# A change to a kernel

A Trainium2 kernel in Tile. Each change is traced through the code before it is run; then its result is given, and at the end why.

## The inputs

From the reference program:

~~~python
D_MODEL = 1024
BATCH = 1
SEQ = 1024
DEPTH = 2
GRID_W = 64
CTX_LEN = 256
D_FF = 4 * D_MODEL
EPS = 1e-6
N_EVEN = (DEPTH + 1) // 2
N_ODD = DEPTH // 2
MLSTM_HEADS = 6
MLSTM_DH = 128
D_A = MLSTM_HEADS * MLSTM_DH
D_B = D_MODEL - D_A
FNET_GROUPS = 4
FNET_GC = D_B // FNET_GROUPS
MLSTM_CHUNK = 64
QK_CONV_W = 3
EVEN_IN = 4 * D_A + 4 * MLSTM_HEADS + D_B
DIFF_HEADS = 6
DIFF_DH = 64
DIFF_DV = 2 * DIFF_DH
D_C = DIFF_HEADS * DIFF_DV
D_D = D_MODEL - D_C
CONV_W = 31
ODD_IN = 3 * D_C + 2 * D_D
Q_BLOCK = 128
ROPE_BASE = 10000.0
kernel_name = "hybrid_mlstm_fnet_diffattn_conformer_dit"
_first_inputs = setup_inputs
_narrow_inputs = setup_inputs
~~~

The reference program's inputs, by name, type and shape:

~~~text
x: float32 [1, 1024, 1024]
c: float32 [1, 1024]
ctx: float32 [1, 256, 1024]
c_ctx: float32 [1024]
w_mod: float32 [2, 1024, 6144]
b_mod: float32 [2, 6144]
g_norm: float32 [2, 2, 1024]
w_in_even: float32 [1, 1024, 3352]
b_gate: float32 [1, 24]
w_qk_conv: float32 [1, 3, 1536]
g_mlstm_head: float32 [1, 768]
w_out_even: float32 [1, 1024, 1024]
w_in_odd: float32 [1, 1024, 2816]
lam_p: float32 [1, 4, 64]
g_subln: float32 [1, 128]
w_dw: float32 [1, 31, 256]
g_conv_ln: float32 [1, 256]
b_conv_ln: float32 [1, 256]
w_out_odd: float32 [1, 1024, 1024]
w_ff1: float32 [2, 1024, 4096]
w_ff2: float32 [2, 4096, 1024]
g_final: float32 [1024]
~~~

## The kernel

This version passes the check below. Parts that the changes do not touch are left out, as marked.

~~~python
import math
from contextlib import ExitStack, nullcontext
import numpy as np
import concourse.bass as bass
from concourse import mybir
from concourse.masks import make_identity
F32 = mybir.dt.float32
F32R = mybir.dt.float32r
AF = mybir.ActivationFunctionType
ALU = mybir.AluOpType
PSUM = bass.MemoryType.PSUM
DRAM = bass.MemoryType.DRAM
ADD, SUB, MUL, MAX, MIN = ALU.add, ALU.subtract, ALU.mult, ALU.max, ALU.min
P = 128
D = 1024
KT = D // P
T_LAT, T_CTX = 1024, 256
NTOK = T_LAT + T_CTX
NCH = NTOK // P
EPS = 1e-6
TBS = [(0, 512), (512, 512), (1024, 256)]
HB = 3
V_C, V_CC, V_GN, V_BM, V_CONV, V_GH, V_GS, V_DW, V_LNG, V_LNB, V_GF = (
    0, 8, 16, 48, 144, 180, 186, 187, 249, 251, 253)
NVEC = 261
def body(tc, A, out):
    with ExitStack() as es:
        trunk(tc, es, A, out)
def flat(t):
    return t.rearrange("p a b c -> p (a b c)")
def trunk(tc, es, A, out):
    nc = tc.nc
    act, dve, pool, pe, sp = nc.scalar, nc.vector, nc.gpsimd, nc.tensor, nc.sync
    cst = es.enter_context(tc.tile_pool(name="cst", bufs=1))
    wp = es.enter_context(tc.tile_pool(name="wp", bufs=1))
    ap_ = es.enter_context(tc.tile_pool(name="acts", bufs=1))
    psa = es.enter_context(tc.tile_pool(name="psa", bufs=3, space=PSUM))
    psb_stack = es.enter_context(ExitStack())
    cur = {"psb": psb_stack.enter_context(tc.tile_pool(name="psb", bufs=4, space=PSUM))}
    dram = es.enter_context(tc.tile_pool(name="dram", bufs=1, space=DRAM))
    def f(ap):
        return ap.bitcast(F32)
    ident = cst.tile([P, P], F32, name="ident")
    make_identity(nc, ident)
    ones = cst.tile([P, P], F32, name="ones")
    nc.any.memset(ones, 1.0)
    oneD = cst.tile([P, 1], F32, name="oneD")
    nc.any.memset(oneD, 1.0 / D)
    vec = cst.tile([P, NVEC], F32, name="vec")
    sp.dma_start(vec, A["vec"])
    def col(i):
        return vec[:, i:i + 1]
    def acc(w=512):
        t = psa.tile([P, 512], F32, tag="acc", name="acc")
        return t[:, :w]
    def aux(name="aux"):
        return cur["psb"].tile([P, 512], F32, tag="aux", name=name)
    def lone():
        return cur["psb"].tile([P, 512], F32, tag="lone", bufs=1, name="lone")
    def wstage(src, shape):
        st = wp.tile([P, 1024], F32, tag="st", bufs=3, name="st")
        n = int(np.prod(shape))
        v = st[:, :n]
        if len(shape) == 2:
            v = v.rearrange("p (a b) -> p a b", b=shape[1])
        sp.dma_start(v, src)
        return v
    nsplit = [0]
    def wsplit(v, shape, pl=None, tag="wa", bufs=3):
        pl = pl or wp
        n = int(np.prod(shape))
        hi = pl.tile([P, 1024], F32R, tag=tag + "h", bufs=bufs, name=tag + "h")[:, :n]
        lo = pl.tile([P, 1024], F32R, tag=tag + "l", bufs=bufs, name=tag + "l")[:, :n]
        if len(shape) == 2:
            hi = hi.rearrange("p (a b) -> p a b", b=shape[1])
            lo = lo.rearrange("p (a b) -> p a b", b=shape[1])
        act.copy(hi, v)
        dve.tensor_sub(lo, v, f(hi))
        return hi, lo
    def wload(src, shape, pl=None, tag="wa", bufs=3):
        return wsplit(wstage(src, shape), shape, pl, tag, bufs)
    def actpair(tb, pl=None, pre="a", bufs=(32, 16)):
        pl = pl or ap_
        w = TBS[tb][1]
        t, b = (pre + "5", bufs[0]) if w == 512 else (pre + "2", bufs[1])
        hi = pl.tile([P, w], F32R, tag=t, bufs=b, name=t)
        lo = pl.tile([P, w], F32R, tag=t, bufs=b, name=t)
        return hi, lo
    def mm3(ps, lhs, rhs, first, last):
        (lh, ll), (rh, rl) = lhs, rhs
        pe.matmul(ps, lh, rh, start=first, stop=False)
        pe.matmul(ps, lh, rl, start=False, stop=False)
        pe.matmul(ps, ll, rh, start=False, stop=last)
    def proj(ps, w, h, order=range(KT)):
        for n, k in enumerate(order):
            mm3(ps, (w[0][:, k, :], w[1][:, k, :]), h[k], n == 0, n == KT - 1)
    sT = cst.tile([P, KT, 32], F32, name="sT")
    nc.any.memset(sT, 0.0)
    th = cst.tile([P, 16], F32, name="th")
    act.activation(th, vec[:, V_C:V_C + 16], AF.Tanh, scale=0.5)
    cs_ = cst.tile([P, 16], F32, name="cs_")
    dve.scalar_tensor_tensor(cs_, th, 1.0, vec[:, V_C:V_C + 16], ADD, MUL)
    dve.tensor_scalar(sT[:, :, 0], cs_[:, 0:8], 0.5, None, MUL)
    dve.tensor_scalar(sT[:, :, 1], cs_[:, 8:16], 0.5, None, MUL)
    mod = cst.tile([P, 2, 6, 8, 2], F32, name="mod")
    def mod_steps(l, ch, st_fn, nt=8):
        ps = lone()
        for t0 in range(0, 8, nt):
            for k in range(KT):
                st = st_fn(A["w_mod"][l, k, :, ch, t0 * P:(t0 + nt) * P])
                v = st.rearrange("p (t j i) -> p t j i", j=4, i=32)
                for j in range(4):
                    pe.matmul(ps[32 * j:32 * j + 32, t0 * 32:(t0 + nt) * 32], sT[:, k, :], v[:, :, j, :],
                              start=(k == 0), stop=(k == KT - 1), tile_position=(0, 32 * j))
                if k < KT - 1 or t0 + nt < 8:
                    yield
        mt = cst.tile([P, 256], F32, tag="mt", bufs=1, name="mt")
        dve.transpose(mt, ps[:, 0:256])
        b = vec[:, V_BM + (l * 6 + ch) * 8:V_BM + (l * 6 + ch) * 8 + 8]
        for s in range(2):
            dve.tensor_add(mod[:, l, ch, :, s], mt[:, s:256:32], b)
        yield
    def mod_chunk(l, ch, st_fn):
        for _ in mod_steps(l, ch, st_fn):
            pass
    AB = cst.tile([P, 4, 8, 2], F32, name="AB")
    def mod_affine(l, n):
        g = vec[:, V_GN + (2 * l + n) * 8:V_GN + (2 * l + n) * 8 + 8]
        for s in range(2):
            dve.scalar_tensor_tensor(AB[:, 2 * l + n, :, s], mod[:, l, 3 * n + 1, :, s], 1.0, g, ADD, MUL)
    def sq_acc(tmp, x, k, tot):
        w = x.shape[-1]
        if k == 0:
            act.activation(tot[:, :w], x, AF.Square)
        else:
            s = tmp()
            act.activation(s[:, :w], x, AF.Square)
            dve.tensor_add(tot[:, :w], tot[:, :w], s[:, :w])
    nhalf = cst.tile([P, 4], F32, name="nhalf")
    nc.any.memset(nhalf, -0.5)
    def rstd_of(tot, w, scale_col, aux=aux):
        n = w // P
        pr = aux()
        for j in range(n):
            pe.matmul(pr[:, j:j + 1], tot[:, j * P:(j + 1) * P], scale_col, start=True, stop=True)
        r4 = cst.tile([P, 4], F32, tag="r4", bufs=2, name="r4")
        dve.tensor_scalar(r4[:, :n], pr[:, :n], EPS, None, ADD)
        q4 = cst.tile([P, 4], F32, tag="q4", bufs=2, name="q4")
        pool.tensor_tensor(q4[:, :n], r4[:, :n], nhalf[:, :n], ALU.pow)
        dg = cst.tile([P, 4, P], F32, tag="dg", bufs=1, name="dg")
        for j in range(n):
            dve.tensor_scalar(dg[:, j, :], ident, q4[:, j:j + 1], None, MUL)
        pe.matmul(pr[:, :w], ones, dg[:, :n, :], start=True, stop=True)
        return pr
    def norm_apply(tmp, x, r, l, n, k, s, tb):
        w = x.shape[-1]
        t = tmp()[:, :w]
        b = mod[:, l, 3 * n, k, s:s + 1]
        dve.scalar_tensor_tensor(t, x, AB[:, 2 * l + n, k, s:s + 1], r[:, :w], MUL, MUL)
        hi, lo = actpair(tb)
        act.activation(hi, t, AF.Identity, bias=b)
        dve.scalar_tensor_tensor(lo, t, b, f(hi), ADD, SUB)
        return hi, lo
    hT = {}
    with tc.tile_pool(name="start", bufs=1) as p0, tc.tile_pool(name="startw", bufs=1) as p0w:
        xs = {(k, tb): p0.tile([P, TBS[tb][1]], F32, name=f"x{k}_{tb}") for tb in (0, 1, 2) for k in range(KT)}
        def tmp():
            return p0.tile([P, 512], F32, tag="tmp", bufs=8, name="tmp")
        def st0(src):
            t = p0w.tile([P, 1024], F32, tag="wm", bufs=6, name="wm")
            sp.dma_start(t, src)
            return t
        def load_xs(tb):
            o, w = TBS[tb]
            for k in range(KT):
                sp.dma_start(xs[k, tb], A["xT"][:, k, o:o + w])
        load_xs(0)
        mod_chunk(0, 1, st0)
        wgf = [wload(A["w_gf"][:, a:b, :], (b - a, 280)) for a, b in ((0, 3), (3, 6), (6, 8))]
        mod_chunk(0, 0, st0)
        load_xs(1)
        load_xs(2)
        mod_affine(0, 0)
        for tb in (0, 1, 2):
            o, w = TBS[tb]
            tot = p0.tile([P, 512], F32, tag="tot", bufs=2, name="tot")
            for k in range(KT):
                sq_acc(tmp, xs[k, tb], k, tot)
            r = rstd_of(tot, w, oneD)
            for k in range(KT):
                hT[k, tb] = norm_apply(tmp, xs[k, tb], r, 0, 0, k, 1 if tb == 2 else 0, tb)
    rb = dram.tile([3, NCH, 2, 2, 2, P], F32, name="rb")
    dc = dram.tile([12, NCH], F32, name="dc")
    hraw = dram.tile([6, P, NTOK], F32, name="hraw")
    og = dram.tile([6, P, NTOK], F32, name="og")
    yf = dram.tile([2, P, NTOK], F32, name="yf")
    csw = cst.tile([P, 3, NCH, 12], F32, name="csw")
    decb = cst.tile([P, 12, NCH], F32, name="decb")
    cwh = cst.tile([P, 36], F32, name="cwh")
    dve.tensor_scalar(cwh, vec[:, V_CONV:V_CONV + 36], 0.5, None, MUL)
    ghh = cst.tile([P, 6], F32, name="ghh")
    dve.tensor_scalar(ghh, vec[:, V_GH:V_GH + 6], 0.5, None, MUL)
    def tok(c):
        tb, off = (c // 4, c % 4 * P) if c < 8 else (2, (c - 8) * P)
        return tb, off
    QS = P ** -0.5
    with ExitStack() as em, ExitStack() as eg:
        pm = em.enter_context(tc.tile_pool(name="mixa", bufs=1, reuse_waits="tile"))
        pf4 = eg.enter_context(tc.tile_pool(name="four", bufs=1, side="right", reuse_waits="tile"))
        pg = eg.enter_context(tc.tile_pool(name="gate", bufs=1, reuse_waits="tile"))
        G = pf4.tile([P, NCH, 24], F32, name="G")
        chd = pg.tile([P, 2, P], F32, name="chd")
        sp.dma_start(chd, A["chd"])
        bg = pf4.tile([P, 24], F32, name="bg")
        sp.dma_start(bg, A["b_gate"].partition_broadcast(P))
        fh = pf4.tile([P, NCH, 256], F32R, name="fh")
        fl = pf4.tile([P, NCH, 256], F32R, name="fl")
        for c in range(NCH):
            tb, off = tok(c)
            ps = acc(280)
            for k in range(KT):
                w = wgf[k // 3]
# ... lines 223 to 228 left out
        LI = pg.tile([P, NCH, 64], F32, name="LI")
        LF = pg.tile([P, NCH, 64], F32, name="LF")
# ... lines 231 to 236 left out
        def g12(name):
            return pg.tile([P, NCH, 2, 6], F32, name=name)
# ... lines 239 to 252 left out
        def rows(name):
            return pg.tile([64, NTOK], F32, name=name)
        RI, RF, M, F_ = rows("RI"), rows("RF"), rows("M"), rows("F_")
        for src, dst in ((LI, RI), (LF, RF)):
# ... lines 257 to 262 left out
        def rv(t, a, b):
            return t[32:64, b - 1::-1] if a == 0 else t[32:64, b - 1:a - 1:-1]
        def scan(o, d0, d1, init, op0, op1):
            dve.tensor_tensor_scan(o, d0, d1, init, op0, op1)
# ... lines 267 to 274 left out
        mn, mp, fl_, dcy = (pg.tile([64, NCH], F32, name=n) for n in ("mn", "mp", "fl_", "dcy"))
# ... lines 276 to 286 left out
        dve.tensor_sub(fl_, fl_, mn)
        def ch(t):
            return t.rearrange("p (c t) -> p c t", t=P)
        def columns(q, src):
            for c0 in (0, 8):
                n = min(8, NCH - c0)
                ps = aux("pst")
                for c in range(c0, c0 + n):
                    pe.transpose(ps[:, (c - c0) * 64:(c - c0 + 1) * 64], src[:, c * P:(c + 1) * P],
                                 ident[0:64, 0:64])
                v = ps[:, :n * 64].rearrange("p (c d x) -> p c d x", d=2, x=32)
                dve.tensor_copy(csw[:, q, c0:c0 + n, :].rearrange("p c (d x) -> p c d x", d=2),
                                v[:, :, :, 0:6])
        def to_rb(kind, t):
            for d in range(2):
                for g in range(3):
                    a = 32 * d + 2 * g
                    sp.dma_start(rb[g, :, kind, d].rearrange("c h t -> h c t"), ch(t)[a:a + 2])
# ... lines 305 to 313 left out
        for q, src in ((2, M), (0, RI), (1, RF)):
# ... lines 315 to 318 left out
        def qk_tile(dst, h, hh, wcol):
            w = wload(A["w_qk0"][wcol], (KT, P))
            u = pm.tile([P, NTOK + 4], F32, tag="u", bufs=1, name="u")
# ... lines 322 to 328 left out
            for tb, (o, n) in enumerate(TBS):
                b = o if tb < 2 else o + 2
                y = pm.tile([P, 512], F32, tag="cy", bufs=2, name="cy")[:, :n]
                t = pm.tile([P, 512], F32, tag="ct", bufs=2, name="ct")[:, :n]
# ... lines 333 to 338 left out
        def qk_proj(g, which):
            t = {}
            for tb, (o, n) in enumerate(TBS):
                tg, b = ("qk5", 6) if n == 512 else ("qk2", 3)
                t[tb] = pm.tile([P, 2, n], F32, tag=tg, bufs=b, name=tg)
            for hh in range(2):
                qk_tile(t, 2 * g + hh, hh, 6 * which + 2 * g + hh)
            return t
        k0 = qk_proj(0, 1)
# ... lines 348 to 355 left out
        def chan(zs, W, o0):
            n = W // 2
            for m in range(2):
                z0, y1 = (pm.tile([P, 512], F32, tag="ct", bufs=2, name="ct") for _ in range(2))
                z1, y0 = (pm.tile([P, 512], F32, tag="cy", bufs=2, name="cy") for _ in range(2))
# ... lines 361 to 376 left out
        for m in range(2):
            for k in range(2):
                mm3(zc[m][:, :256], (fh[:, 8 + k, m * P:(m + 1) * P], fl[:, 8 + k, m * P:(m + 1) * P]),
                    (th_[:, k, :], tl_[:, k, :]), k == 0, k == 1)
        chan([(z[:, 0:P], z[:, P:256]) for z in zc], T_CTX, T_LAT)
        eg.close()
        pb = em.enter_context(tc.tile_pool(name="mixb", bufs=1, reuse_waits="tile"))
        def v_proj0(g):
            v = {}
            wv = [wload(A["w_v0"][g][:, a:a + 4, :], (4, 256)) for a in (0, 4)]
            for c in (9, 8, 7, 6, 5, 4, 3, 2, 1, 0):
                tb, off = tok(c)
                ps = acc(256)
                for kk in range(KT):
                    w = wv[kk // 4]
                    mm3(ps, tuple(t[:, off:off + P] for t in hT[kk, tb]),
                        (w[0][:, kk % 4, :], w[1][:, kk % 4, :]), kk == 0, kk == KT - 1)
                v[c] = pb.tile([P, 2, P + 1], F32, tag="v", bufs=13, name="v")
                nc.any.memset(v[c][:, :, P:P + 1], 1.0)
                act.copy(v[c][:, :, 0:P], ps.rearrange("p (h d) -> p h d", d=P))
            return v
        def pv3(t):
            return t[:, 0:2 * (P + 1)].rearrange("p (h d) -> p h d", d=P + 1)
        def stm(src):
            t = pb.tile([P, 512], F32, tag="stm", bufs=2, name="stm")
            sp.dma_start(t, src)
            return t
        def all_mods():
            for l, c in [(0, 2), (0, 4), (0, 3), (0, 5)] + [(1, c) for c in (1, 0, 2, 4, 3, 5)]:
                yield from mod_steps(l, c, stm, 4)
        mods = all_mods()
        def mods_on(n):
            for _ in range(n):
                next(mods, None)
        def st_update(g, c, d, k, v, old):
            tb, off = tok(c)
            pk = aux("pk")
            kw = pb.tile([P, 2, P], F32, tag="kw", bufs=2, name="kw")
            for hh in range(2):
                pe.transpose(pk[:, hh * P:(hh + 1) * P], k[tb][:, hh, off:off + P], ident)
            for hh in range(2):
                j = 6 * d + 2 * g + hh
                act.activation(kw[:, hh, :], pk[:, hh * P:(hh + 1) * P], AF.Copy, scale=csw[:, 1, c, j:j + 1])
            pu = aux("pu")
            for hh in range(2):
                pe.matmul(pv3(pu)[:, hh, :], kw[:, hh, :], v[c][:, hh, :], start=True, stop=True)
            new = pb.tile([P, 2, P + 1], F32, tag="c" + "fb"[d], bufs=(3, 10)[d], name="c" + "fb"[d])
            if old is None:
                act.copy(new, pv3(pu))
            else:
                for hh in range(2):
                    j = 6 * d + 2 * g + hh
                    dve.scalar_tensor_tensor(new[:, hh, :], old[:, hh, :], decb[:, j, c:c + 1], pv3(pu)[:, hh, :],
                                             MUL, ADD)
            return new
        def mlstm(g, q, k, v):
# ... lines 433 to 441 left out
            for c in order_f:
                tb, off = tok(c)
                bc = pb.tile([P, 2, 2, 2, P], F32, tag="bc", bufs=2, name="bc")
                sp.dma_start(bc, rb[g, c].partition_broadcast(P))
                E = pb.tile([P, 2, 2, P], F32, tag="E", bufs=2, name="E")
# ... lines 447 to 458 left out
                qs = pb.tile([P, 2, 2, P], F32, tag="qs", bufs=2, name="qs")
# ... lines 460 to 475 left out
                dd = pb.tile([P, 2, 2], F32, tag="dd", bufs=2, name="dd")
# ... lines 477 to 480 left out
                ht = pb.tile([P, 2, P], F32, tag="ht", bufs=2, name="ht")
                jk = pb.tile([P, P], F32, tag="jk", bufs=1, name="jk")
                ss = pb.tile([P, 2], F32, tag="ss", bufs=2, name="ss")
# ... lines 484 to 489 left out
                rs = pb.tile([P, 2], F32, tag="rs", bufs=2, name="rs")
                pool.tensor_tensor(rs, ss, nhalf[:, 0:2], ALU.pow)
                ph = aux("ph")
                ho = pb.tile([P, 2, P], F32, tag="ho", bufs=2, name="ho")
                for hh in range(2):
                    dve.tensor_scalar(ht[:, hh, :], ht[:, hh, :], rs[:, hh:hh + 1], None, MUL)
                    pe.transpose(ph[:, hh * P:(hh + 1) * P], ht[:, hh, :], ident)
                    act.activation(ho[:, hh, :], ph[:, hh * P:(hh + 1) * P], AF.Copy,
                                   scale=ghh[:, 2 * g + hh:2 * g + hh + 1])
                mods_on(3)
                sp.dma_start(hraw[2 * g:2 * g + 2, :, c * P:(c + 1) * P].rearrange("h p t -> p h t"), ho)
        def o_tile(w, h, tb):
            o, n = TBS[tb]
            ps = acc(n)
            proj(ps, w, [hT[k, tb] for k in range(KT)])
            t = pm.tile([P, 512], F32, tag="ct", bufs=2, name="ct")[:, :n]
            act.activation(t, ps, AF.Tanh, scale=0.5)
            sp.dma_start(og[h, :, o:o + n], t)
        qk = (q0, k0)
        for g in range(3):
            v = v_proj0(g)
            mlstm(g, *qk, v)
            if g < 2:
                k0 = qk_proj(g + 1, 1)
                qk = (qk_proj(g + 1, 0), k0)
        mods_on(160)
        mod_affine(0, 1)
        mod_affine(1, 0)
        mod_affine(1, 1)
        for h in range(3):
            w = wload(A["w_o0"][h], (KT, P))
            for tb in (0, 1, 2):
                o_tile(w, h, tb)
        wo = [wload(A["w_o0"][h], (KT, P)) for h in (3, 4, 5)]
        for tb in (0, 1, 2):
            for h in (3, 4, 5):
                o_tile(wo[h - 3], h, tb)
    def strm(tb):
        return 1 if tb == 2 else 0
    class Res:
        def __init__(self, l, tmp):
            self.l, self.tmp, self.x, self.tot, self.bank = l, tmp, {}, {}, lone
        def update(self, ps, ch, fo, tb, norm, seg=None):
            xt, s = self.x[fo, tb], strm(tb)
            if seg:
                xt = xt[:, seg[1]:seg[1] + seg[2]]
            with tc.high_priority():
                dve.scalar_tensor_tensor(xt, ps, mod[:, self.l, ch, fo, s:s + 1], xt, MUL, ADD)
            if norm:
                key = seg or tb
                if fo == 0:
                    self.tot[key] = self.tmp()
                with tc.high_priority() if seg else nullcontext():
                    sq_acc(self.tmp, xt, fo, self.tot[key])
        def out_mm(self, w, cat, fo, tb, order):
            ps = acc(TBS[tb][1])
            proj(ps, w, [cat[k, tb] for k in range(KT)], order)
            self.update(ps, 2, fo, tb, True)
        def norm2(self, tb):
            r = rstd_of(self.tot[tb], TBS[tb][1], oneD, self.bank)
            return lambda: {(k, tb): norm_apply(self.tmp, self.x[k, tb], r, self.l, 1, k, strm(tb), tb) for k in range(KT)}
    def mlp(res, pf, pw, p2, tbs, h2, segs, finish, pre, lead):
        l = res.l
        nh = A["ff1"].shape[1]
        first = nh % HB or HB
        blocks = [list(range(first))] + [list(range(b, b + HB)) for b in range(first, nh, HB)]
        def load(hd, w1, w2):
            if hd not in w1:
                w1[hd] = wload(A["ff1"][l, hd], (KT, P))
            if hd not in w2:
                w2[hd] = wload(A["ff2"][l, hd], (1024,), pw, "wb")
        def up(w1, tb):
            n = TBS[tb][1]
            ps = acc(n)
            proj(ps, w1, [h2[k, tb] for k in range(KT)])
            r = pf.tile([P, 512], F32, tag="s5", bufs=13, name="s5")[:, :n]
            act.activation(r, ps, AF.Relu)
            act.activation(r, r, AF.Square)
            hi, lo = actpair(tb, p2 if tb == 2 else pf, "s", (13, 6))
            act.copy(hi, r)
            dve.tensor_sub(lo, r, f(hi))
            return hi, lo
        def down(blk, w2, s, fo, seg, norm):
            tb, a, n = seg
            ps = aux("ff2")[:, :n]
            for j, hd in enumerate(blk):
                mm3(ps, tuple(t[:, fo * P:(fo + 1) * P] for t in w2[hd]), tuple(t[:, a:a + n] for t in s[hd, tb]),
                    j == 0, j == len(blk) - 1)
            res.update(ps, 5, fo, tb, norm, seg if norm else None)
        def ups(blk, w1, w2, s, tb):
            for hd in blk:
                load(hd, w1, w2)
                s[hd, tb] = up(w1[hd], tb)
        torder = list(dict.fromkeys(g[0] for g in segs))
        w1, w2, s = {}, {}, {}
        for i, tb in enumerate(torder):
            for bi, blk in enumerate(blocks[:lead]):
                if lead > 1:
                    w1, w2, s = {}, {}, {}
                ups(blk, w1, w2, s, tb)
                if bi == 0 and i + 1 < len(torder):
                    pre[torder[i + 1]]()
                for fo in range(KT):
                    down(blk, w2, s, fo, (tb, 0, TBS[tb][1]), False)
        for blk in blocks[lead:-1]:
            w1, w2, s = {}, {}, {}
            for hd in blk:
                load(hd, w1, w2)
                for tb in tbs:
                    s[hd, tb] = up(w1[hd], tb)
            for fo in range(KT):
                for tb in tbs:
                    down(blk, w2, s, fo, (tb, 0, TBS[tb][1]), False)
        blk, late = blocks[-1], []
        w1, w2, s = {}, {}, {}
        two = len(torder) == 2
        ups(blk, w1, w2, s, torder[0])
        for i, tb in enumerate(torder):
            if i + 1 < len(torder):
                ups(blk[:1] if two else blk, w1, w2, s, torder[i + 1])
            elif two:
                ups(blk[1:], w1, w2, s, tb)
            for fn in late:
                fn()
            late = []
            for seg in segs:
                if seg[0] == tb:
                    for fo in range(KT):
                        down(blk, w2, s, fo, seg, True)
                        if fo == 3:
                            for fn in late:
                                fn()
                            late = []
                    late = [finish(seg, rstd_of(res.tot[seg], seg[2], oneD, acc if two and seg == segs[-1] else lone))]
        for fn in late:
            fn()
    def split_act(t, tb):
        hi, lo = actpair(tb)
        act.copy(hi, t)
        dve.tensor_sub(lo, t, f(hi))
        return hi, lo
    def cat0(k, tb):
        o, w = TBS[tb]
        st = wp.tile([P, 1024], F32, tag="st", bufs=3, name="st")
        a = st[:, :w]
        if k < 6:
            b = st[:, 512:512 + w]
            sp.dma_start(a, hraw[k, :, o:o + w])
            sp.dma_start(b, og[k, :, o:o + w])
            dve.scalar_tensor_tensor(a, b, 1.0, a, ADD, MUL)
        else:
            sp.dma_start(a, yf[k - 6, :, o:o + w])
        return split_act(a, tb)
    xd = dram.tile([P, KT, T_LAT], F32, name="xd")
    h1 = {}
    with ExitStack() as ef:
        pfw, pfx, pf, pfy = (ef.enter_context(tc.tile_pool(name=n, bufs=1, reuse_waits="tile"))
                             for n in ("ffw0", "ffx0", "ff0", "ffy0"))
        def tmp():
            return pf.tile([P, 512], F32, tag="s5", bufs=13, name="s5")
        res = Res(0, tmp)
        cat = {}
        order = (6, 7, 0, 1, 2, 3, 4, 5)
        ws = [wload(A["w_out0"][fo], (KT, P)) for fo in range(2)]
        for tb in (0, 1, 2):
            for k in order:
                cat[k, tb] = cat0(k, tb)
        for tb in (0, 1, 2):
            o, w = TBS[tb]
            for k in range(KT):
                tg, b = ("x5", 8) if tb < 2 else ("x2", 4)
                res.x[k, tb] = (pfx if tb == 1 or tb == 2 and k < 4 else pfy).tile([P, w], F32, tag=tg, bufs=b, name=tg)
        for fo in range(5):
            w = ws[fo] if fo < 2 else wload(A["w_out0"][fo], (KT, P))
            for tb in (0, 1, 2):
                o, n = TBS[tb]
                for k in range(fo * 2, min(8, fo * 2 + 2)):
                    sp.dma_start(res.x[k, tb], A["xT"][:, k, o:o + n])
                res.out_mm(w, cat, fo, tb, order)
        wl = [wload(A["w_out0"][fo], (KT, P), pfw, "wb") for fo in range(5, 8)]
        h2, late = {}, {}
        for tb in (0, 2, 1):
            for fo in range(5, 8):
                res.out_mm(wl[fo - 5], cat, fo, tb, order)
            if tb == 2:
                h2.update(late[0]())
            late[tb] = res.norm2(tb)
        pre = {tb: lambda tb=tb: h2.update(late[tb]()) for tb in (1, 2)}
        def fin0(seg, r):
            tb, o, w = seg[0], *TBS[seg[0]]
            def apply():
                for k in range(KT):
                    if tb < 2:
                        sp.dma_start(xd[:, k, o:o + w], res.x[k, tb])
                    h1[k, tb] = norm_apply(tmp, res.x[k, tb], r, 1, 0, k, strm(tb), tb)
            return apply
        mlp(res, pf, pfw, pfy, (0, 1, 2), h2, [(tb, 0, TBS[tb][1]) for tb in (0, 2, 1)], fin0, pre, 1)
    lam_init = 0.8 - 0.6 * math.exp(-0.3 * 1)
    ha = dram.tile([6, P, T_LAT], F32, name="ha")
    yd = dram.tile([2, P, T_LAT], F32, name="yd")
    qd = dram.tile([3, 4, 2, 2, 32, T_LAT], F32R, name="qd")
    kd = dram.tile([3, 4, 2, 2, 32, NTOK], F32R, name="kd")
    e1, er = ExitStack(), ExitStack()
    pv = e1.enter_context(tc.tile_pool(name="val1", bufs=1, reuse_waits="tile"))
    pm = e1.enter_context(tc.tile_pool(name="mix1", bufs=1, reuse_waits="tile"))
    pc = er.enter_context(tc.tile_pool(name="proj1", bufs=1, side="right", reuse_waits="tile"))
    psb_stack.close()
    psb2 = e1.enter_context(tc.tile_pool(name="psb2", bufs=2, space=PSUM, reuse_waits="tile"))
    cur["psb"] = psb2
    pss = e1.enter_context(tc.tile_pool(name="pss", bufs=3, space=PSUM, reuse_waits="tile"))
    dwh = pv.tile([P, 62], F32, name="dwh")
    dve.tensor_scalar(dwh, vec[:, V_DW:V_DW + 62], 0.5, None, MUL)
    lnh = pv.tile([P, 4], F32, name="lnh")
    dve.tensor_scalar(lnh, vec[:, V_LNG:V_LNG + 4], 0.5, None, MUL)
    gsl = pv.tile([P, 1], F32, name="gsl")
    dve.tensor_scalar(gsl, col(V_GS), 1.0 - lam_init, None, MUL)
    one256 = pv.tile([P, P], F32, name="one256")
    nc.any.memset(one256, 1.0 / 256)
    lp = pv.tile([P, 4, 64], F32, name="lp")
    sp.dma_start(lp, A["lam_p"].partition_broadcast(P))
    lq = pv.tile([P, 2, 64], F32, name="lq")
    dve.tensor_mul(lq[:, 0, :], lp[:, 0, :], lp[:, 1, :])
    dve.tensor_mul(lq[:, 1, :], lp[:, 2, :], lp[:, 3, :])
    ls = pv.tile([P, 2], F32, name="ls")
    dve.tensor_reduce(ls, lq, mybir.AxisListType.X, ADD)
    act.activation(ls, ls, AF.Exp)
    nlam = pv.tile([P, 1], F32, name="nlam")
    dve.tensor_sub(nlam, ls[:, 1:2], ls[:, 0:1])
    dve.tensor_scalar(nlam, nlam, -lam_init, None, ADD)
    def hk(tb):
        return [h1[k, tb] for k in range(KT)]
    z = []
    def glu(m):
        wg = wload(A["w_glu"][2 + m], (KT, P))
        wa = wload(A["w_glu"][m], (KT, P))
        u = pc.tile([P, T_LAT + 30], F32, tag="uz", bufs=3, name="uz")
        nc.any.memset(u[:, 0:15], 0.0)
        nc.any.memset(u[:, T_LAT + 15:], 0.0)
        for tb in (0, 1):
            o = TBS[tb][0]
            pg_, pa_ = acc(), acc()
            proj(pg_, wg, hk(tb))
            t = pc.tile([P, 512], F32, tag="rt", bufs=3, name="rt")
            act.activation(t, pg_, AF.Tanh, scale=0.5)
            proj(pa_, wa, hk(tb))
            dve.scalar_tensor_tensor(u[:, 15 + o:15 + o + 512], t, 1.0, pa_, ADD, MUL)
        return u
    def conv(m, u):
        zm = pc.tile([P, T_LAT + 30], F32, tag="uz", bufs=3, name="uz")[:, 0:T_LAT]
        dve.tensor_scalar(zm, u[:, 0:T_LAT], dwh[:, m:m + 1], None, MUL)
        for j in range(1, 31):
            dve.scalar_tensor_tensor(zm, u[:, j:j + T_LAT], dwh[:, 2 * j + m:2 * j + m + 1], zm, MUL, ADD)
        z.append(zm)
    def layernorm_silu():
        for tb in (0, 1):
            o = TBS[tb][0]
            pmn = acc()
            for m in range(2):
                pe.matmul(pmn, one256, z[m][:, o:o + 512], start=(m == 0), stop=(m == 1))
            zt = pc.tile([P, 512], F32, tag="rt", bufs=3, name="rt")
            tq = pc.tile([P, 512], F32, tag="rt", bufs=3, name="rt")
            for m in range(2):
                dve.tensor_sub(z[m][:, o:o + 512], z[m][:, o:o + 512], pmn)
                act.activation(tq if m else zt, z[m][:, o:o + 512], AF.Square)
            dve.tensor_add(zt, zt, tq)
            r = rstd_of(zt, 512, one256[:, 0:1], acc)
            for m in range(2):
                v = z[m][:, o:o + 512]
                dve.tensor_mul(v, v, r)
                act.activation(v, v, AF.Identity, scale=lnh[:, m:m + 1], bias=lnh[:, 2 + m:3 + m])
                t = pc.tile([P, 512], F32, tag="rt", bufs=3, name="rt")
                act.activation(t, v, AF.Tanh)
                dve.scalar_tensor_tensor(v, t, 1.0, v, ADD, MUL)
                sp.dma_start(yd[m, :, o:o + 512], v)
    def to_stack(dst, g, half, t, o, n, sc):
        hi = pc.tile([P, 512], F32R, tag="rh", bufs=2, name="rh")[:, :n]
        lo = pc.tile([P, 512], F32R, tag="rh", bufs=2, name="rh")[:, :n]
        act.activation(hi, t, AF.Copy, scale=sc)
        dve.scalar_tensor_tensor(lo, t, sc, f(hi), MUL, SUB)
        for kind, s in ((0, hi), (1, lo)):
            sp.dma_start(f(dst[g, :, kind, half, :, o:o + n]), f(s))
    def rope_proj(g, q):
        w = [wload(A["w_qk1"][q, g, half], (KT, P)) for half in range(2)]
        dst, sc = (kd, 1.0) if q else (qd, 0.125)
        for tb in ((0, 1, 2) if q else (0, 1)):
            o, n = TBS[tb]
            pA, pB = acc(n), acc(n)
            proj(pA, w[0], hk(tb))
            proj(pB, w[1], hk(tb))
            t = [pc.tile([P, 512], F32, tag="rt", bufs=3, name="rt")[:, :n] for _ in range(3 if tb < 2 else 2)]
            if tb == 2:
                act.copy(t[0], pA)
                act.copy(t[1], pB)
                to_stack(dst, g, 0, t[0], o, n, sc)
                to_stack(dst, g, 1, t[1], o, n, sc)
                continue
            c_, s_ = (pc.tile([P, 512], F32, tag=x, bufs=1, name=x) for x in ("rc", "rs"))
            sp.dma_start(c_, A["rope"][0, :, o:o + n])
            sp.dma_start(s_, A["rope"][1, :, o:o + n])
            dve.tensor_mul(t[0], pA, c_)
            dve.tensor_mul(t[1], pB, s_)
            dve.tensor_sub(t[2], t[0], t[1])
            dve.tensor_mul(t[0], pA, s_)
            dve.tensor_mul(t[1], pB, c_)
            to_stack(dst, g, 0, t[2], o, n, sc)
            dve.tensor_add(t[0], t[0], t[1])
            to_stack(dst, g, 1, t[0], o, n, sc)
    def v_proj(g):
        wv = [wload(A["w_v1"][g][:, a:a + 4, :], (4, 256)) for a in (0, 4)]
        v = {}
        for c in (0, 1, 2, 3, 8, 9, 4, 5, 6, 7):
            tb, off = tok(c)
            ps = acc(256)
            for kk in range(KT):
                w = wv[kk // 4]
                mm3(ps, tuple(t[:, off:off + P] for t in h1[kk, tb]),
                    (w[0][:, kk % 4, :], w[1][:, kk % 4, :]), kk == 0, kk == KT - 1)
            vt = pv.tile([P, 256], F32, tag="v", bufs=13, name="v")
            act.copy(vt, ps)
            v[c] = vt
        return v
    SEG = ((0, 512), (512, 512), (1024, 256))
    AX = mybir.AxisListType.X
    def attention(g, v, tb_major):
        K, Q = {}, {}
        its = [(0, 0), (1, 0), (1, 1), (0, 1)] if tb_major else [(hh, tb) for hh in (0, 1) for tb in (0, 1)]
        for hh, tb in its:
            o = TBS[tb][0]
            for m in range(2):
                if (hh, m) not in K:
                    K.pop((1 - hh, m), None)
                    K[hh, m] = pm.tile([P, NTOK], F32R, tag="K", bufs=3, name="K")
                    sp.dma_start(f(K[hh, m]), f(kd[g, 2 * hh + m].rearrange("a b i t -> (a b i) t")))
                Q[m] = pm.tile([P, 2, 512], F32R, tag="Q", bufs=3, name="Q")
                for kind in range(2):
                    src = qd[g, 2 * hh + m, kind].rearrange("b i t -> (b i) t")[:, o:o + 512]
                    for dup in range(2):
                        sp.dma_start(f(Q[m][64 * dup:64 * dup + 64, kind, :]), f(src))
            for qb in range(4):
                p = []
                Z = pt.tile([P, 2, 3], F32, tag="Z", bufs=3, name="Z")
                for m in range(2):
                    S, mx = [], pt.tile([P, 3], F32, tag="mx", bufs=3, name="mx")
                    for i, (a, n) in enumerate(SEG):
                        s_ = acc(n) if tb_major and tb == 0 and m else pss.tile([P, 512], F32, tag="S", name="S")[:, :n]
                        for kind in range(2):
                            pe.matmul(s_, Q[m][:, kind, qb * P:(qb + 1) * P], K[hh, m][:, a:a + n],
                                      start=(kind == 0), stop=(kind == 1))
                        dve.tensor_reduce(mx[:, i:i + 1], s_, AX, MAX)
                        S.append(s_)
                    nm = pt.tile([P, 1], F32, tag="nm", bufs=3, name="nm")
                    dve.tensor_reduce(nm, mx, AX, MAX, negate=True)
                    e = pt.tile([P, NTOK], F32, tag=f"p{m}", bufs=2, name=f"p{m}")
                    for i, (a, n) in enumerate(SEG):
                        act.activation(e[:, a:a + n], S[i], AF.Exp, bias=nm, accum_out=Z[:, m, i:i + 1])
                    p.append(e)
                zs = pt.tile([P, 4], F32, tag="zs", bufs=3, name="zs")
                dve.tensor_reduce(zs[:, 0:2], Z, AX, ADD)
                dve.reciprocal(zs[:, 2:4], zs[:, 0:2])
                c1 = pt.tile([P, 1], F32, tag="c1", bufs=2, name="c1")
# ... lines 850 to 852 left out
                for c0 in (0, 4, 8):
                    n = min(4, NCH - c0)
                    pT = aux("pT")
                    for c in range(c0, c0 + n):
                        pe.transpose(pT[:, (c - c0) * P:(c - c0 + 1) * P], p[0][:, c * P:(c + 1) * P], ident)
                    aT = pt.tile([P, 512], F32, tag="aT", bufs=3, name="aT")
                    act.copy(aT[:, :n * P], pT[:, :n * P])
                    po = aux("po") if po is None else po
                    for c in range(c0, c0 + n):
                        pe.matmul(po[:, 0:P], aT[:, (c - c0) * P:(c - c0 + 1) * P], v[c][:, hh * P:(hh + 1) * P],
                                  start=(c == 0), stop=(c == NCH - 1))
                ob = pt.tile([P, P], F32, tag="ob", bufs=2, name="ob")
                ss = pt.tile([P, 2], F32, tag="ss", bufs=2, name="ss")
# ... lines 866 to 869 left out
                act.activation(ob, po[:, 0:P], AF.Copy, scale=ss[:, 1:2])
                pe.transpose(po[:, P:2 * P], ob, ident)
                oo = pt.tile([P, P], F32, tag="oo", bufs=2, name="oo")
                act.activation(oo, po[:, P:2 * P], AF.Copy, scale=gsl)
                t0 = o + qb * P
                sp.dma_start(ha[2 * g + hh, :, t0:t0 + P], oo)
    pt = e1.enter_context(tc.tile_pool(name="att", bufs=1, reuse_waits="tile"))
    def qk_proj1(g):
        rope_proj(g, 1)
        rope_proj(g, 0)
    v = v_proj(0)
    u = [glu(0)]
    qk_proj1(0)
    conv(0, u[0])
    attention(0, v, False)
    u.append(glu(1))
    qk_proj1(1)
    v = v_proj(1)
    conv(1, u[1])
    attention(1, v, False)
    layernorm_silu()
    qk_proj1(2)
    v = v_proj(2)
    er.close()
    attention(2, v, True)
    def cat1(k, tb):
        o, w = TBS[tb]
        a = wp.tile([P, 1024], F32, tag="st", bufs=3, name="st")[:, :w]
        sp.dma_start(a, (ha[k] if k < 6 else yd[k - 6])[:, o:o + w])
        return split_act(a, tb)
    px = es.enter_context(tc.tile_pool(name="x0", bufs=1, side="right", reuse_waits="tile"))
    order = (6, 7, 0, 1, 2, 3, 4, 5)
    res = Res(1, lambda: px.tile([P, 512], F32, tag="t", bufs=5, name="t"))
    cat, h2 = {}, {}
    def load_x(pl, tb):
        o, w = TBS[tb]
        for k in range(KT):
            res.x[k, tb] = pl.tile([P, w], F32, tag="x", bufs=8, name="x")
            sp.dma_start(res.x[k, tb], xd[:, k, o:o + w])
    def out_rows(tb):
        for k in order:
            cat[k, tb] = cat1(k, tb)
        for fo in range(KT):
            res.out_mm(wload(A["w_out1"][fo], (KT, P)), cat, fo, tb, order)
        h2.update(res.norm2(tb)())
    res.bank = aux
    load_x(px, 0)
    out_rows(0)
    e1.close()
    psb3 = es.enter_context(tc.tile_pool(name="psb3", bufs=4, space=PSUM, reuse_waits="tile"))
    cur["psb"] = psb3
    res.bank = lone
    pfw, pfx, pf = (es.enter_context(tc.tile_pool(name=n, bufs=1, reuse_waits="tile")) for n in ("ffw1", "ffx1", "ff1"))
    load_x(pfx, 1)
    def fin1(seg, r):
        tb, a, n = seg
        o = TBS[tb][0] + a
        def apply():
            for k in range(KT):
                t = res.x[k, tb][:, a:a + n]
                dve.scalar_tensor_tensor(t, t, col(V_GF + k), r[:, :n], MUL, MUL)
                sp.dma_start(out[:, k, o:o + n], t)
        return apply
    mlp(res, pf, pfw, None, (0, 1), h2, [(0, 0, 512), (1, 0, 256), (1, 256, 256)], fin1, {1: lambda: out_rows(1)}, 2)
def fourier_tables():
    def pos(T):
        t, k = np.arange(T)[:, None], np.arange(T // 2)[None, :]
        ang = 2 * np.pi * ((t * k) % T) / T
        c, s = np.cos(ang), np.sin(ang)
        s[:, 0] = 1.0 - 2.0 * (np.arange(T) % 2)
        return (np.concatenate([c, s], axis=1) / np.sqrt(T)).astype(np.float32)
    j = np.arange(64)
    ang = 2 * np.pi * (np.outer(j, j) % 64) / 64
    chd = np.zeros((P, 2, P), np.float32)
    for q, m in enumerate((np.cos(ang), np.sin(ang))):
        chd[0:64, q, 0:64] = chd[64:, q, 64:] = (m / 8.0).astype(np.float32)
    return pos(T_LAT).reshape(8, P, 1024), pos(T_CTX).reshape(2, P, 256).transpose(1, 0, 2), chd
def rope_tables():
    t = np.arange(T_LAT)
    inv = np.float32(10000.0) ** (-np.arange(16, dtype=np.float32) / np.float32(16))
    ang = np.concatenate([(t // 64).astype(np.float32)[:, None] * inv, (t % 64).astype(np.float32)[:, None] * inv], 1)
    ang = np.tile(ang.T, (4, 1))
    return np.stack([np.cos(ang), np.sin(ang)]).astype(np.float32)
def layout(inputs):
# ... lines 954 to 957 left out
    cols = [i["c"][0], i["c_ctx"], i["g_norm"], i["b_mod"], i["w_qk_conv"][0], i["g_mlstm_head"][0],
            i["g_subln"][0], i["w_dw"][0], i["g_conv_ln"][0], i["b_conv_ln"][0], i["g_final"]]
    a["vec"] = np.concatenate([v.reshape(-1, P) for v in cols], axis=0).T
    we = i["w_in_even"][0]
    def cols128(w):
        return w.reshape(KT, P, -1, P).transpose(2, 1, 0, 3)
    a["w_qk0"] = cols128(we[:, 0:1536])
    a["w_v0"] = we[:, 1536:2304].reshape(KT, P, 3, 256).transpose(2, 1, 0, 3)
    a["w_o0"] = cols128(we[:, 2304:3072])
    a["w_gf"] = we[:, 3072:3352].reshape(KT, P, 280).transpose(1, 0, 2)
    a["b_gate"] = i["b_gate"][0]
    a["tabl"], a["tabc"], a["chd"] = fourier_tables()
    a["w_out0"], a["w_out1"] = cols128(i["w_out_even"][0]), cols128(i["w_out_odd"][0])
    wo = i["w_in_odd"][0]
    a["w_glu"] = cols128(wo[:, 2304:2816])
    a["w_v1"] = wo[:, 1536:2304].reshape(KT, P, 3, 256).transpose(2, 1, 0, 3)
    a["w_qk1"] = wo[:, 0:1536].reshape(KT, P, 2, 3, 4, 2, 32).transpose(2, 3, 5, 1, 0, 4, 6)
    a["lam_p"] = i["lam_p"][0]
    a["rope"] = rope_tables()
    a["ff1"] = np.stack([cols128(i["w_ff1"][l]) for l in range(2)])
    a["ff2"] = i["w_ff2"].reshape(2, -1, P, D)
    a["w_mod"] = i["w_mod"].reshape(2, KT, P, 6, D)
    return {k: np.ascontiguousarray(v) for k, v in a.items()}
def kernel(**inputs):
    import concourse.bacc as bacc
    import concourse.tile as tile
    from concourse.bass_utils import run_bass_kernel_spmd
    nc = bacc.Bacc("TRN2", target_bir_lowering=False, num_devices=1, dynamic_dma_scratch_size=1024)
    arrays, A = {}, {}
    for n, v in layout(inputs).items():
        arrays[f"in_{n}_dram"] = v
        A[n] = nc.dram_tensor(f"in_{n}_dram", v.shape, mybir.dt.from_np(v.dtype), kind="ExternalInput").ap()
    out = nc.dram_tensor("out_0_dram", (P, KT, T_LAT), F32, kind="ExternalOutput").ap()
    with tile.TileContext(nc) as tc:
        body(tc, A, out)
    r = run_bass_kernel_spmd(nc, [arrays], core_ids=[0])
# ... lines 994 to 996 left out
~~~

## The check

Each version is built for the chip and then run in the instruction-level simulator with its race detector on. The run must end, and the outputs must be finite and agree with the reference within bounds. A version can fail by a data race, a semaphore race, a deadlock, NaN or inf, wrong values, a read of memory that it has not written, or a refusal by the build. The simulator fills memory that was never written with NaN and refuses most reads of bytes that still belong to an earlier tile. Tile gives a tile its slot at its first write; tiles of one tag take their slots in the order in which the code first writes them, while other ready work may be reordered; a deadlock over slots is found when the kernel is built.

## Change 1, to the kernel above

~~~diff
--- before.py
+++ after.py
@@ -123,10 +123,38 @@
     def mod_chunk(l, ch, st_fn):
         for _ in mod_steps(l, ch, st_fn):
             pass
+    one1 = cst.tile([P, 33], F32, name="one1")
+    nc.any.memset(one1, 0.0)
+    nc.any.memset(one1[:, 1:2], 1.0)
+    def mod_steps_dve(l, ch, ns):
+        b0 = V_BM + (l * 6 + ch) * 8
+        for q in range(4):
+            av = [cst.tile([P, 256], F32, tag="av0", bufs=1, name="av0"),
+                  cst.tile([P, 256], F32, tag="av1", bufs=1, name="av1")][:ns]
+            for k0 in (0, 4):
+                w = wstage(A["w_mod"][l, k0:k0 + 4, :, ch, q * 256:(q + 1) * 256].rearrange("k p c -> p k c"), (4, 256))
+                for k in range(k0, k0 + 4):
+                    for s in range(ns):
+                        if k == 0:
+                            dve.tensor_scalar(av[s], w[:, 0, :], sT[:, 0, s:s + 1], None, MUL)
+                        else:
+                            dve.scalar_tensor_tensor(av[s], w[:, k - k0, :], sT[:, k, s:s + 1], av[s], MUL, ADD)
+                    yield
+            ps = lone()
+            for s in range(ns):
+                v = av[s].rearrange("p (t j i) -> p t j i", j=4, i=32)
+                for j in range(4):
+                    pe.matmul(ps[32 * j:32 * j + 32, 0:64], one1[:, 1 - s:33 - s], v[:, :, j, :], start=(s == 0),
+                              stop=(s == ns - 1), tile_position=(0, 32 * j))
+            mt = cst.tile([P, 4, P], F32, tag="mq", bufs=1, name="mq")[:, 0, 0:64]
+            dve.transpose(mt, ps[:, 0:64])
+            for s in range(ns):
+                dve.tensor_add(mod[:, l, ch, 2 * q:2 * q + 2, s], mt[:, s:64:32], vec[:, b0 + 2 * q:b0 + 2 * q + 2])
+            yield
     AB = cst.tile([P, 4, 8, 2], F32, name="AB")
-    def mod_affine(l, n):
+    def mod_affine(l, n, ns=2):
         g = vec[:, V_GN + (2 * l + n) * 8:V_GN + (2 * l + n) * 8 + 8]
-        for s in range(2):
+        for s in range(ns):
             dve.scalar_tensor_tensor(AB[:, 2 * l + n, :, s], mod[:, l, 3 * n + 1, :, s], 1.0, g, ADD, MUL)
     def sq_acc(tmp, x, k, tot):
         w = x.shape[-1]
@@ -194,7 +222,7 @@
     hraw = dram.tile([6, P, NTOK], F32, name="hraw")
     og = dram.tile([6, P, NTOK], F32, name="og")
     yf = dram.tile([2, P, NTOK], F32, name="yf")
-    csw = cst.tile([P, 3, NCH, 12], F32, name="csw")
+    csw = cst.tile([P, 3 * NCH * 12], F32, tag="csw", name="csw").rearrange("p (a b c) -> p a b c", b=NCH, c=12)
     decb = cst.tile([P, 12, NCH], F32, name="decb")
     cwh = cst.tile([P, 36], F32, name="cwh")
     dve.tensor_scalar(cwh, vec[:, V_CONV:V_CONV + 36], 0.5, None, MUL)
@@ -402,7 +430,7 @@
             sp.dma_start(t, src)
             return t
         def all_mods():
-            for l, c in [(0, 2), (0, 4), (0, 3), (0, 5)] + [(1, c) for c in (1, 0, 2, 4, 3, 5)]:
+            for l, c in ((0, 2), (0, 4), (0, 3), (0, 5)):
                 yield from mod_steps(l, c, stm, 4)
         mods = all_mods()
         def mods_on(n):
@@ -514,8 +542,6 @@
                 qk = (qk_proj(g + 1, 0), k0)
         mods_on(160)
         mod_affine(0, 1)
-        mod_affine(1, 0)
-        mod_affine(1, 1)
         for h in range(3):
             w = wload(A["w_o0"][h], (KT, P))
             for tb in (0, 1, 2):
@@ -548,7 +574,7 @@
         def norm2(self, tb):
             r = rstd_of(self.tot[tb], TBS[tb][1], oneD, self.bank)
             return lambda: {(k, tb): norm_apply(self.tmp, self.x[k, tb], r, self.l, 1, k, strm(tb), tb) for k in range(KT)}
-    def mlp(res, pf, pw, p2, tbs, h2, segs, finish, pre, lead):
+    def mlp(res, pf, pw, p2, tbs, h2, segs, finish, pre, lead, side):
         l = res.l
         nh = A["ff1"].shape[1]
         first = nh % HB or HB
@@ -598,8 +624,12 @@
                 for tb in tbs:
                     s[hd, tb] = up(w1[hd], tb)
             for fo in range(KT):
+                for _ in range(3):
+                    next(side, None)
                 for tb in tbs:
                     down(blk, w2, s, fo, (tb, 0, TBS[tb][1]), False)
+        for _ in side:
+            pass
         blk, late = blocks[-1], []
         w1, w2, s = {}, {}, {}
         two = len(torder) == 2
@@ -683,7 +713,13 @@
                         sp.dma_start(xd[:, k, o:o + w], res.x[k, tb])
                     h1[k, tb] = norm_apply(tmp, res.x[k, tb], r, 1, 0, k, strm(tb), tb)
             return apply
-        mlp(res, pf, pfw, pfy, (0, 1, 2), h2, [(tb, 0, TBS[tb][1]) for tb in (0, 2, 1)], fin0, pre, 1)
+        def mods1():
+            for c in (1, 0, 2, 4, 3, 5):
+                yield from mod_steps_dve(1, c, 2 if c < 2 else 1)
+            mod_affine(1, 0)
+            mod_affine(1, 1, 1)
+        mlp(res, pf, pfw, pfy, (0, 1, 2), h2, [(tb, 0, TBS[tb][1]) for tb in (0, 2, 1)], fin0, pre, 1,
+            mods1())
     lam_init = 0.8 - 0.6 * math.exp(-0.3 * 1)
     ha = dram.tile([6, P, T_LAT], F32, name="ha")
     yd = dram.tile([2, P, T_LAT], F32, name="yd")
@@ -930,7 +966,7 @@
                 dve.scalar_tensor_tensor(t, t, col(V_GF + k), r[:, :n], MUL, MUL)
                 sp.dma_start(out[:, k, o:o + n], t)
         return apply
-    mlp(res, pf, pfw, None, (0, 1), h2, [(0, 0, 512), (1, 0, 256), (1, 256, 256)], fin1, {1: lambda: out_rows(1)}, 2)
+    mlp(res, pf, pfw, None, (0, 1), h2, [(0, 0, 512), (1, 0, 256), (1, 256, 256)], fin1, {1: lambda: out_rows(1)}, 2, iter(()))
 def fourier_tables():
     def pos(T):
         t, k = np.arange(T)[:, None], np.arange(T // 2)[None, :]
~~~

### Trace

1. The diff, in order:
 - `one1` is a new [P,33] tile in pool `cst`.
 - `mod_steps_dve` brings new `cst` tags `av0` and `av1` ([P,256], bufs=1) and `mq` ([P,4,P], bufs=1). It uses `st` slots through `wstage` and the `lone` bank.
 - `mod_affine` gains `ns`.
 - `csw` becomes a flat [P,360] tile, rearranged.
 - `all_mods` covers layer 0 only, and two `mod_affine` calls go.
 - `mlp` gains `side`, pulled three times per `fo` in the middle blocks and then drained.
 - `mods1()` feeds layer 0's `mlp`; layer 1 gets `iter(())`.

2. `one1`. `one1[:, 1 - s:33 - s]` for s=0 is columns 1..32 with the one in position 0. For s=1 it is columns 0..31 with the one in position 1. Row s of each 32-row block therefore gets the partition sum of `av[s]`, and the other rows get zero.

3. Accumulation flags. With ns=2, s=0 runs j=0..3 with start, then s=1 without start. Does one j's start clear another j's bits? The Trainium skill's PSUM page puts the zero region at bank × written quadrants, and each j writes its own quadrant `32 * j:32 * j + 32`. All starts precede all s=1 matmuls, so the sums hold. With ns=1 one matmul per j has both start and stop.

4. Indices. q=0 stages channels 0..255, split as t (2), j (4), i (32). `ps[32j+s, 32t+i]` becomes `mt[32j+i, 32t+s]` after the 32×32 block transpose. `mt[:, s:64:32]` picks t=0,1 and is added to `vec[:, b0 + 2 * q:b0 + 2 * q + 2]`. For q=3 that is t=6,7, the last two. The source slice is [4,P,256], rearranged to [P,4,256], which matches the 1024-element stage.

5. Is a stream-1 column read that was never written? Chunks 2..5 of layer 1 write s=0 only, and `mod_affine(1, 1, 1)` writes s=0 only. Layer 1's `norm2` and `update` use `strm(tb)` with tb in (0,1), so s=0. `fin0` reads n=0 for tb=2 with s=1, which is chunks 0 and 1, run with ns=2. Closed by `2 if c < 2 else 1`.

6. Step count. nh=32 and first=2, so there are 11 blocks. `blocks[1:-1]` is 9 blocks, giving 9·8·3=216 pulls. The generator yields 8+1 per q, 36 per chunk, 216 in all. The drain `for _ in side` then runs both `mod_affine` calls, before any `finish` closure reads them.

7. Slots of `lone` and `st`. Layer 0's `late[0]`, `late[2]` and `late[1]` are all consumed before the middle loop, because lead=1 and each `pre[...]` is called in the lead loop. Each q writes `lone` and transposes it with no yield in between.
 A staged `w` may straddle a block start, where six `wload` calls want `st`. Its remaining readers need only `w`, `av` and `sT`, all free of those loads, so they can be scheduled. No cycle appears. With ns=1 the `av1` tile is created without a write and takes no slot then.

8. `csw`: 3·10·12=360 words, 1440 bytes, as before. Both printed uses, `csw[:, q, c0:c0+n, :]` and `csw[:, 1, c, j:j + 1]`, index the rearranged view with the same order. No alias is made by `tag="csw"`, since nothing else in the diff carries that tag.

9. Space. `cst` stays open to the end, so its growth counts in every phase. The growth is 132 (`one1`) + 1024 + 1024 + 2048 = 4228 bytes per partition, 4256 if rounded to 32. `mt` (1024) and `dg` (2048) keep their own tags, so nothing is given back. Layer 0's feed-forward phase holds these at once:
 - `acts`: `a5` 32·2048 + `a2` 16·1024 = 81920.
 - `wp`: `st` 3·4096, `wah` and `wal` 3·4096 each = 36864.
 - `ffw0`: `wbh` and `wbl` 3·4096 each = 24576.
 - `ffx0`: `x5` 8·2048 + `x2` 4·1024 = 20480.
 - `ff0`: `s5` 13·2048 = 26624; `tmp` and `actpair(..., "s", (13, 6))` share that tag.
 - `ffy0`: `x5` 16384 + `x2` 4096 + `s2` 6·1024 = 26624.

 These come to 217088.

10. `cst` before the change, raw bytes: `ident` 512, `ones` 512, `oneD` 4, `vec` 1044, `sT` 1024, `th` 64, `cs_` 64, `mod` 768, `mt` 1024, `AB` 256, `nhalf` 16, `r4` 32, `q4` 32, `dg` 2048, `csw` 1440, `decb` 480, `cwh` 144, `ghh` 24. The sum is 9488. The phase total before the change is 226576 bytes.

11. The limit. The Trainium skill's SBUF page gives 224 KiB of active memory per partition on trn2, which is 229376 bytes, with the DMA-descriptor scratch taken from it. The kernel sets `dynamic_dma_scratch_size=1024`. The passing version fits even if 1024 bytes per partition are reserved: 226576 + 1024 = 227600, leaving 1776.
 After the change the tiles alone come to 226576 + 4228 = 230804, which is 1428 bytes over 229376 with no scratch or padding counted.

12. Can an overlap rescue the sum? `p0`, `p0w`, `mixa`, `four`, `gate` and `mixb` are closed by then and are not in it. `ffw0`, `ffx0`, `ff0` and `ffy0` are entered together into `ef` and stay open over the `mlp` call. All 32 `a5` and 16 `a2` slots are declared in `acts` for the whole run. `av0`, `av1` and `mq` are each written in this very phase, under tags no other tile carries. Nothing in the printed lines shares their bytes.

13. Left-out lines in `mlstm`, `chan`, `qk_tile` and others lie in phases whose pools are closed here. They could only add to the pools still open, such as `cst`, so the bound stands.

14. Weighing. The arithmetic, the flags, the step count and the tile order all hold. What remains is the allocation: three new tags and `one1` exceed the free bytes of layer 0's feed-forward phase on every schedule. The forecast is that the build stops for lack of SBUF space before anything is simulated.

Verdict before the run: the build refuses it (chance of passing: 5 in 100).

### Result

The version was refused by the build.

~~~text
ValueError: Not enough space for pool "mixb" with 53.5 kb per partition, max_allocated=0 in MemoryType.SB. There was 50.25 kb per partition left
  Pool allocated at kernel.py:411
  line 1028, in kernel: body(tc, A, out)
  line 27, in body: with ExitStack() as es:
~~~

## Trying a fix

Step 9 found it: `av0`, `av1` and `mq` add 4096 of the 4228 bytes in `cst`. `mixb` meets the overflow first, 53.5 kb against 50.25 kb left. Returning 3.25 kb requires reusing dead slots; `mt`, `csw` and `dg` match in size and pool.

~~~diff
--- before.py
+++ after.py
@@ -130,6 +130,5 @@
         b0 = V_BM + (l * 6 + ch) * 8
         for q in range(4):
-            av = [cst.tile([P, 256], F32, tag="av0", bufs=1, name="av0"),
-                  cst.tile([P, 256], F32, tag="av1", bufs=1, name="av1")][:ns]
+            av = [cst.tile([P, 256], F32, tag=t, bufs=1, name=t) for t in ("mt", "csw")[:ns]]
             for k0 in (0, 4):
                 w = wstage(A["w_mod"][l, k0:k0 + 4, :, ch, q * 256:(q + 1) * 256].rearrange("k p c -> p k c"), (4, 256))
@@ -147,5 +146,5 @@
                     pe.matmul(ps[32 * j:32 * j + 32, 0:64], one1[:, 1 - s:33 - s], v[:, :, j, :], start=(s == 0),
                               stop=(s == ns - 1), tile_position=(0, 32 * j))
-            mt = cst.tile([P, 4, P], F32, tag="mq", bufs=1, name="mq")[:, 0, 0:64]
+            mt = cst.tile([P, 4, P], F32, tag="dg", bufs=1, name="dg")[:, 0, 0:64]
             dve.transpose(mt, ps[:, 0:64])
             for s in range(ns):
~~~

Only `one1` still grows `cst`, so `mixb` should find 54.25 kb for its 53.5 kb. The printed readers of `csw` and `mt` precede layer 0's `mlp`, and `dg` is consumed inside `rstd_of`, so slot waits point backwards. The new risk is a reader in left-out lines, or the attention phase, whose printed pools nearly fill SBUF with `one1` added. Passing is likely. Chance of passing: 87 in 100.

The patched version passed the check.

The run confirms that the space now suffices; the patched version was not run on a chip. It cures the fault and keeps the whole change. "match in size" is loose for `csw`, which holds 360 words where `av1` needs 256. "requires" is too strong: smaller tiles or fewer `bufs` return bytes too, though shrinking `stm` in `mixb` alone would leave layer 0's feed-forward phase too full. No run tested either hunk alone.

## Why change 1 failed

The rule comes from the message: a pool needs its whole size free in each partition when it is placed. Before the change `mixb` was protected by a spare of 928 bytes, about 55712 left against 54784 needed. The printed `pb` tiles reach that need only if each is padded to 32 bytes, which is an inference. The new tiles cost more than the spare, and tiles of one tag share that tag's slots (a single one with `bufs=1`, as here), so reuse returns the bytes.

On a chip. The build refuses this version, so no program exists and nothing reaches a chip.

The trace in hindsight. The forecast was right. Steps 9 to 11 decided it, by charging the growth to `cst` in every phase. The place was not foreseen: step 12 sets `mixb` aside as closed by the feed-forward phase, and the trace never sums the phase in which it is open, where the shortfall was 3328 bytes. The feed-forward shortfall of 1428 raw bytes recounts correctly, but the failing build stopped before it could show; the patched version, with only `one1` added, sits near 226880 padded bytes there. The refusal did not settle steps 2 to 8; the passing run agrees with them for the patched version, save that there the second `av` tile shares the slot of `csw`, so the last sentence of step 8 no longer holds, and with ns=1 that tile is not created, unlike in step 7.

To carry over. When tiles are added to a pool that stays open over several phases, charge their padded bytes to each of those phases, and sum the open pools wherever another pool is placed, not only in the phase that uses the new tiles.
